# A change to a kernel

A Trainium2 kernel in raw Bass. Each change is traced through the code before it is run; then its result is given, and at the end why.

## The inputs

From the reference program:

~~~python
D_MODEL = 1024
BATCH = 1
SEQ = 512
DEPTH = 2
CHUNK = 64
N_META = 16
Q_BLOCK = 128
EPS = 1e-5
N_A_LAYERS = DEPTH // 2
N_B_LAYERS = DEPTH - N_A_LAYERS
DIFF_HEAD_DIM = 64
DIFF_HEADS = D_MODEL // (2 * DIFF_HEAD_DIM)
DIFF_V_DIM = 2 * DIFF_HEAD_DIM
ROPE_THETA = 500000.0
ROT_DIM = DIFF_HEAD_DIM // 4
MLA_HEADS = D_MODEL // 64
MLA_NOPE = 64
MLA_ROPE = 32
MLA_V = 64
Q_LORA = 3 * D_MODEL // 8
KV_LORA = D_MODEL // 4
MLA_ROPE_THETA = 10000.0
D_FF = 128 * ((8 * D_MODEL // 3 + 127) // 128)
CONV_W = 3
DEPTH_2 = 1
CONV_WIDTH = D_MODEL
CONV_K = 3
HEAD_DIM = 64
N_Q_HEADS = 8
N_KV_HEADS = 2
GQA_GROUP = N_Q_HEADS // N_KV_HEADS
WINDOW = 128
BLOCK = WINDOW
ROPE_THETA_2 = 10000.0
Q_WIDTH = N_Q_HEADS * HEAD_DIM
KV_WIDTH = N_KV_HEADS * HEAD_DIM
D_FF_2 = 2816
FFN_CONV_K = 3
IN_SIZES = (CONV_WIDTH, CONV_WIDTH, CONV_WIDTH, Q_WIDTH, KV_WIDTH, KV_WIDTH, D_MODEL, D_MODEL)
IN_WIDTH = sum(IN_SIZES)
IN_SPLITS = tuple(int(c) for c in np.cumsum(IN_SIZES)[:-1])
def setup_inputs(seed=0):
    out = dict(first_inputs(seed))
    for name, value in second_inputs(seed + 1).items():
        if name != "x":
            out[name + "_2"] = value
    return out
def setup_inputs(seed=0):
    import zlib
    import numpy as np
    out = dict(_drawn_inputs(seed))
    spreads = {}
    factors = {'kv_norm': 8.0,
     'kv_a_norm': 8.0,
     'b_attn_norm': 8.0,
     'b_q_a_norm': 8.0,
     'ffn_conv_b': 7.058,
     'norm_mix_w_2': 2.924,
     'b_attn_out_2': 44.136,
     'sinks_2': 43.346,
     'norm_ffn_w_2': 13.546,
     'ffn_conv_b_2': 18.775,
     'norm_final_w_2': 8.3,
     'b_in_2': 3.637}
    for name, (base, spread) in spreads.items():
        noise = np.random.default_rng([zlib.crc32(name.encode()), seed]).standard_normal(out[name].shape)
        drawn = base * np.exp(spread * noise) if base else spread * noise
        out[name] = __import__('jax').numpy.asarray(drawn.astype(out[name].dtype))
    for name, factor in factors.items():
        out[name] = (out[name] * factor).astype(out[name].dtype)
    return out
~~~

## The kernel

This version passes the check below. Parts that the changes do not touch are left out, as marked.

~~~python
from collections import namedtuple
from contextlib import ExitStack
import numpy as np
import concourse.bass as bass
from concourse import mybir
F32 = mybir.dt.float32
F32R = mybir.dt.float32r
I32 = mybir.dt.int32
ALU = mybir.AluOpType
ACT = mybir.ActivationFunctionType
AX = mybir.AxisListType
P = 128
# ... lines 13 to 83 left out
def down_phases():
    found, s = {}, 0
    for layer, (j, tl, T, g0) in enumerate(((J_F0, TL_F0, T1, G_F0), (J_F1, TL_F1, T2, G_F1), (J_F2, TL_F2, T2, G_F2))):
        if layer == 2:
            found["gates"] = Down(s, None, J_GT, TL_GT, T2, None, TILES_G // 2)
# ... lines 89 to 96 left out
DOWNS = down_phases()
C_A11, C_S1, C_S2, C_A12, C_S3, C_S4, C_A22 = range(7)
CHUNK = HW // 2
SUM_AT = {C_S3: 0, C_S4: 1}
SUM_BANK = {C_S1: 6, C_S2: 7}
RAW_AT = {C_A12: 0, C_A11: 1, C_A22: 2}
SUM_STEP = {C_S1: 2, C_S2: 3, C_S4: 3, C_S3: 4}
CHUNK_ORDER = [(0, C_A11), (0, C_S1), (0, C_A12), (0, C_S2), (1, C_A11), (0, C_S3), (0, C_S4)]
CHUNK_ORDER += [(p, c) for p in range(1, TILES_G // 2) for c in range(C_A22) if (p, c) not in CHUNK_ORDER]
def ring(j):
    return (j + 2 * sum(d.n // FAST_PAIRS for d in DOWNS.values() if d.j < j)) % 4
def chunk_slot(d, p, c):
    return (2 * ring(d.j) + 7 * p + c) % 8
def after_down(j):
    return j in [d.j + 2 * d.n for d in DOWNS.values()]
# ... lines 112 to 173 left out
def program(nc, x_t, stream, params, positions, out):
    tabs_dram = nc.inline_tensor(rotary_tables(), "rotary_tables").ap()
    consts_dram = nc.inline_tensor(shape_constants(), "shape_constants").ap()
    with ExitStack() as ctx:
# ... lines 178 to 534 left out
        def lo_at(d, p, c):
            if c == C_A22:
                return lo_ready, d.j + 2 * p + 2
            if c in (C_S1, C_S2):
                return chunk_lo_dve, 8 * d.s + 2 * p + c
            return chunk_lo, 16 * d.s + 4 * p + {C_A11: 1, C_A12: 2, C_S3: 3, C_S4: 4}[c]
# ... lines 541 to 600 left out
        def _(pool):
# ... lines 602 to 642 left out
            for d in DOWNS.values():
                lo_parts(begun, d.j)
                for c in (C_A11, C_A12, C_S3, C_S4):
                    lo_chunk(d, 0, c)
                lo_chunk(d, 1, C_A11), lo_chunk(d, 0, C_A22)
                for p in range(1, d.n):
                    for c in (C_A11, C_A12, C_S3, C_S4, C_A22)[p == 1:]:
# ... lines 650 to 661 left out
        def _(pe):
# ... lines 663 to 736 left out
            def form(d, c, q):
                H = d.T // 2
                if d.f is None and c in (C_S2, C_S3, C_A22):
                    n = (C_S2, C_S3, C_A22).index(c)
                    return gate_hi[:, q, n, :], gate_low(q)[:, n, :]
                if c in (C_S2, C_S3, C_A22):
                    n = (C_S2, C_S3, C_A22).index(c)
                    return form_hi[:, q, n, 0:H], form_lo[:, q, n, 0:H]
                k = 2 * q + (1 if c in (C_A12, C_S4) else 0)
                cols = slice(H, 2 * H) if c in (C_S1, C_S4) else slice(0, H)
# ... lines 747 to 749 left out
            def product(d, p, c, q0=0, q1=4):
                a, b, cc = pair_banks(p)
                bank = {C_A12: a, C_S1: b, C_S4: b}[c] if c in (C_A12, C_S1, C_S4) else cc
                if not q0:
                    pe.wait_ge(*lo_at(d, p, c))
                    if c == C_A11 and p > 1:
                        pe.wait_ge(tile_taken, d.tl + 2 * p - 2)
                    if c == C_S1:
                        pe.wait_ge(tile_taken, d.tl + (2 * p - 2 if p > 1 else p - 1))
                    if c == C_S2:
                        pe.wait_ge(u_copied, 8 * d.s + 2 * p + 1)
                    if c == C_S3:
                        pe.wait_ge(u_copied, 8 * d.s + 2 * p + 2)
                    if c == C_S4:
# ... lines 764 to 766 left out
                opens = c in (C_A11, C_S1, C_A12)
                out_ap, slot = ps[:, bank, 0:d.T // 2], chunk_slot(d, p, c)
                for q in range(q0, q1):
                    if p == 0:
                        if d.f is None and c in (C_S2, C_S3, C_A22):
                            pe.wait_ge(xf_ready, q + 1)
                        elif d.f is None:
                            pe.wait_ge(xs_ready, 2 * q + (2 if c in (C_A12, C_S4) else 1))
                        elif c in (C_S2, C_S3, C_A22):
                            pe.wait_ge(form_ready, 5 * d.f + q + (2 if c == C_A22 and q == 3 else 1))
                        else:
                            pe.wait_ge(g_ready, d.g0 + 2 * q + (2 if c in (C_A12, C_S4) else 1))
# ... lines 779 to 785 left out
            def down(d):
                product(d, 0, C_A11), product(d, 0, C_S1)
                product(d, 0, C_A12, 0, 3), product(d, 0, C_S2, 0, 3), product(d, 1, C_A11, 0, 2)
                product(d, 0, C_A12, 3), product(d, 0, C_S2, 3), product(d, 1, C_A11, 2)
                product(d, 0, C_S3), product(d, 0, C_S4), product(d, 0, C_A22)
# ... lines 791 to 793 left out
            def ffn(j, tl, x0, g0, T, norm, Tn=None, layer=0):
                Tn = Tn or T
                for n, g in enumerate(GROUPS):
# ... lines 797 to 799 left out
                    if (layer, n) in DOWNS:
                        down(DOWNS[layer, n])
# ... lines 802 to 1231 left out
            down(DOWNS["gates"])
# ... lines 1233 to 1240 left out
        def _(dve):
# ... lines 1242 to 1321 left out
            def weight_sum(d, p, c):
                j, b, steps = d.j + 2 * p, p % 2, 16 * d.s + 4 * p
                a11, a12, a21, a22 = [raw_chunk(d, p, n) for n in (1, 0, 3, 2)]
                s1, s2 = [ps[:, SUM_BANK[c], 0:CHUNK] for c in (C_S1, C_S2)]
                s3, s4 = sums_of(d)[:, b, 0, :], sums_of(d)[:, b, 1, :]
                if c == C_S1:
                    dve.wait_ge(*raw_loaded_at(j))
                    dve.wait_ge(*raw_loaded_at(j + 1))
                    wait(dve, chunk_lo_dve, 8 * d.s + 2 * p)
                    V.tensor_tensor(s1, a21, a22, ALU.subtract).then_inc(sum_step, 1)
                elif c == C_S2:
                    dve.wait_ge(sum_step, steps + 1)
                    V.tensor_tensor(s2, a11, s1, ALU.subtract).then_inc(sum_step, 1)
                elif c == C_S4:
                    wait(dve, chunk_lo, 16 * d.s + 4 * (p - 1))
                    dve.wait_ge(sum_step, steps + 2)
                    V.tensor_tensor(s4, a12, s2, ALU.subtract).then_inc(sum_step, 1)
                else:
                    V.tensor_tensor(s3, a21, a11, ALU.subtract).then_inc(sum_step, 1)
            def weight_sums(d, p):
                for c in (C_S1, C_S2, C_S4, C_S3):
                    weight_sum(d, p, c)
# ... lines 1344 to 1348 left out
            def products_taken(d, p):
# ... lines 1350 to 1353 left out
                if 0 < p < d.n - 1:
                    weight_sums(d, p + 1)
                dve.wait_ge(*used_at(d, p, C_S1))
                V.tensor_tensor(last, ps[:, b, 0:H], last, ALU.add).then_inc(post_step, 1)
                def seventh_added():
                    dve.wait_ge(*used_at(d, p, C_S3))
                    dve.wait_ge(*post_at(d, p, 1))
                    V.tensor_tensor(last, ps[:, cc, 0:H], last, ALU.add).then_inc(post_step, 1)
                if not p:
                    weight_sum(d, 1, C_S1), weight_sum(d, 1, C_S2)
                    seventh_added()
                    weight_sum(d, 1, C_S4), weight_sum(d, 1, C_S3)
                if p:
                    seventh_added()
                if p + 1 < d.n:
                    sum_low(d, p + 1, C_S1), sum_low(d, p + 1, C_S2)
                dve.wait_ge(u_copied, 8 * d.s + 2 * p + 2)
                V.tensor_tensor(upper, upper, sq[:, p % 2, 0:2 * H], ALU.add).then_inc(post_step, 1)
                dve.wait_ge(*used_at(d, p, C_S4))
# ... lines 1373 to 1486 left out
            def ffn(j, tl, layer, g0, T, norm, norm_next, gain=None, x0=0, Tn=None):
# ... lines 1488 to 1490 left out
                for n, g in enumerate(GROUPS):
                    d = DOWNS[layer, n] if (layer, n) in DOWNS else None
                    if d:
                        def early(m):
                            if m == g - 2:
                                weight_sum(d, 0, C_S1)
                        def between(m):
                            if m == g - 2:
                                weight_sum(d, 0, C_S2), weight_sum(d, 0, C_S4)
                            if m == g - 1:
                                sum_low(d, 0, C_S1), sum_low(d, 0, C_S2)
                        for m in range(g):
                            ffn_pair(j + 2 * m, tl + 2 * m, m, f + m, layer, g0 + m, T, Tn, 0, d,
                                     lambda: early(m), lambda: between(m))
                            if m == g - 2:
                                weight_sum(d, 0, C_S3)
# ... lines 1507 to 1913 left out
                        window_output(u)
                    if m == unit2_at(u) + 1:
                        window_scores(u)
                if m < TILES_C:
                    dve.wait_ge(half_done, J_C + m + 1)
                    wait(dve, y_ready, m - 1)
                    V.tensor_tensor(y_val[:, m % 2, :], result(J_C + m, T2), r_c, ALU.mult).then_inc(tile_taken, 1)
                for u in range(8):
                    if m == unit2_at(u) + 1:
                        window_probs(u)
                if 2 <= m < 2 + KD:
                    hm = h[:, m - 2, META:T1]
                    V.scalar_tensor_tensor(hm, hm, pcol("final_norm", m - 2), r[:, 0:T2], ALU.mult,
                                           ALU.mult).then_inc(h2_ready, 1)
                if m - 1 in (0, 2, 3, 4, 5):
                    rotate2(m - 1)
                jj, part = divmod(m - 1 - 6, 3)
                if 0 <= jj < KD and part:
                    mix(jj, part == 1)
            def gate_operands(q):
                values = y_val[:, 0:2, :]
                pair = slice(2 * q, 2 * q + 2)
                wait(dve, xs_ready, 2 * q)
                wait(dve, xf_ready, q)
                V.tensor_tensor(values, x_hi[:, pair, 0:T2].bitcast(F32), x_lo[:, pair, 0:T2].bitcast(F32),
                                ALU.add).then_inc(xs_step, 1)
                dve.wait_ge(xs_step, 5 * q + 1)
                left, right = slice(0, HT), slice(HT, T2)
                even, odd = y_val[:, 0, :], y_val[:, 1, :]
                V.tensor_tensor(even[:, left], even[:, left], r_c[:, left], ALU.mult).then_inc(xs_step, 1)
                V.tensor_tensor(gate_even, even[:, right], r_c[:, right], ALU.mult).then_inc(xs_step, 1)
                dve.wait_ge(xs_step, 5 * q + 3)
                V.tensor_tensor(even[:, right], gate_even, even[:, left], ALU.subtract).then_inc(xs_step, 1)
                V.tensor_tensor(odd, odd, r_c, ALU.mult).then_inc(xs_step, 1)
                dve.wait_ge(xs_step, 5 * q + 5)
                V.tensor_tensor(gate_temp[:, 0, :], odd[:, right], even[:, right], ALU.add).then_inc(xf_step, 1)
                V.tensor_tensor(gate_temp[:, 1, :], odd[:, right], gate_even, ALU.add).then_inc(xf_step, 1)
                dve.wait_ge(xf_step, 3 * q + 1)
                V.tensor_tensor(gate_temp[:, 2, :], odd[:, left], gate_temp[:, 0, :], ALU.subtract).then_inc(xf_step, 1)
                for e in range(2):
                    dve.wait_ge(xs_hi_done, 2 * q + e + 1)
                    V.tensor_tensor(x_lo[:, 2 * q + e, 0:T2], y_val[:, e, :], x_hi[:, 2 * q + e, 0:T2].bitcast(F32),
                                    ALU.subtract).then_inc(xs_ready, 1)
                dve.wait_ge(xf_hi_done, q + 1)
                V.tensor_tensor(gate_low(q), gate_temp, gate_hi[:, q, :, :].bitcast(F32),
                                ALU.subtract).then_inc(xf_ready, 1)
            def attention_operand(g):
                parts(o2[:, g, :], x_hi[:, 2 * g, 0:T2], x_lo[:, 2 * g, 0:T2], xh_done, X_AO + g, x_ready)
            def gates_taken(d, p):
                a, b, cc = pair_banks(p)
                last = gate_last[:, p % 2, :]
                if 0 < p < d.n - 1:
                    weight_sums(d, p + 1)
                dve.wait_ge(*used_at(d, p, C_S1))
                if p > 1:
                    dve.wait_ge(tile_taken, d.tl + 2 * p - 2)
                V.tensor_copy(last, ps[:, b, 0:HT]).then_inc(post_step, 1)
                def seventh_added():
                    dve.wait_ge(*used_at(d, p, C_S3))
                    dve.wait_ge(*post_at(d, p, 1))
                    V.tensor_tensor(last, ps[:, cc, 0:HT], last, ALU.add).then_inc(post_step, 1)
                if p == 0:
                    weight_sums(d, 1)
                if p == d.n - 1:
                    attention_operand(0), attention_operand(1)
                seventh_added()
                if p + 1 < d.n:
                    sum_low(d, p + 1, C_S1), sum_low(d, p + 1, C_S2)
                dve.wait_ge(u_copied, 8 * d.s + 2 * p + 2)
                dve.wait_ge(*used_at(d, p, C_S4))
                V.tensor_tensor(cut(y_val[:, p % 2, :], T1), ps[:, a:a + 2, 0:HT],
                                cut(sq[:, p % 2, 0:T2], T1), ALU.add).then_inc(post_step, 2)
                if 0 < p <= KD // 2:
                    pair = slice(2 * p - 2, 2 * p)
                    dve.wait_ge(tile_taken, d.tl + 2 * p)
                    V.tensor_tensor(mixed[:, pair, :], mixed[:, pair, :], gate_c[:, pair, 0:T2],
                                    ALU.mult).then_inc(mixed_step, 1)
                if p == d.n - 1:
                    attention_operand(2), attention_operand(3)
            dve.wait_ge(half_done, J_CO)
# ... lines 1994 to 2003 stand in the diff
            dve.wait_ge(mixed_step, KD // 2)
            dve.wait_ge(tile_taken, TL_AO)
            def merged_low(m):
                dve.wait_ge(gh_done, G_MX + m + 1)
                V.tensor_tensor(g_lo[:, m, 0:T2], merged[m % 2], g_hi[:, m, 0:T2].bitcast(F32),
                                ALU.subtract).then_inc(g_ready, 1)
            for m in range(KD):
                if m % 2:
                    dve.wait_ge(half_done, J_AO + m // 2 + 1)
                else:
                    dve.wait_ge(first_of_two_done, m // 2 + 1)
                V.scalar_tensor_tensor(y_val[:, m % 2, :], result(J_AO + m, T2), pcol("b_attn_out", m),
                                       gate(KD + m), ALU.add, ALU.mult).then_inc(tile_taken, 1)
                if m:
                    merged_low(m - 1)
                dve.wait_ge(tile_taken, TL_AO + m + 1)
                wait(dve, g_ready, G_MX + m - 1)
                V.tensor_tensor(merged[m % 2], y_val[:, m % 2, :], mixed[:, m, :], ALU.add).then_inc(merge_step, 1)
            merged_low(KD - 1)
            dve.wait_ge(h2_ready, KD)
            residual(J_MX, TL_MX, T2, N_F2, "norm_ffn2", X_F2)
            ffn(J_F2, TL_F2, 2, G_F2, T2, N_F2, N_FIN2)
        @block.scalar
        def _(act):
            A = nc.scalar
            act.dma_start(par[:, :], params).then_inc(par_loaded, 16)
            def log_exp_tables():
                A.preload_act_table_set("natural_log_exp_and_others")
            def hi_part(j, i=0, stride=4):
                if isinstance(j, int) and j >= HALVES:
                    return
                act.wait_ge(raw_loaded[j % 4], 16 * (j // 4 + 1) + 4 * stride * i)
                wait(act, half_done, j - 3 + stride * i)
                A.activation(w_hi[:, ring(j), :], w_raw[:, j % 4, :], ACT.Copy).then_inc(hi_ready, 1)
            def hi_after(d, m):
                j = d.j + 2 * d.n + m
                act.wait_ge(*raw_loaded_at(j))
                act.wait_ge(*free_at(d, 7 * d.n + 2 * m))
                act.wait_ge(*free_at(d, 7 * d.n + 2 * m + 1))
                A.activation(w_hi[:, ring(j), :], w_raw[:, j % 4, :], ACT.Copy).then_inc(hi_ready, 1)
            def hi_chunk(d, p, c):
                if c in SUM_STEP:
                    act.wait_ge(sum_step, 16 * d.s + 4 * p + SUM_STEP[c])
                else:
                    act.wait_ge(*raw_loaded_at(d.j + 2 * p + (1 if c == C_A22 else 0)))
                act.wait_ge(*free_at(d, 7 * p + c))
                A.activation(chunks_hi[:, chunk_slot(d, p, c), :], chunk_source(d, p, c), ACT.Copy
                             ).then_inc(*((hi_ready, 2) if c == C_A22 else (chunk_hi, 1)))
            def keep(d, p, n):
                act.wait_ge(*used_at(d, p, (C_A11, C_S2)[n]))
                if p > 1:
                    act.wait_ge(*post_at(d, p - 2, kept_step(p - 2)))
                A.activation(kept(d, p, n), ps[:, pair_banks(p)[2], 0:d.T // 2], ACT.Copy).then_inc(u_copied, 1)
            def down(d, hidden):
                hi_chunk(d, 1, C_A11), hi_chunk(d, 0, C_A22)
                keep(d, 0, 0)
                q, H, jj = FAST_PAIRS - 1, d.T // 2, 2 * FAST_PAIRS - 1
                act.wait_ge(hid_step, hidden)
                A.activation(g_hi[:, jj, 0:2 * H], hid[:, 0:2 * H], ACT.Copy).then_inc(gh_done, 1)
                x = forms[:, 0:3 * H].rearrange("p (n t) -> p n t", n=3)
                for n0, n1, count in ((0, 2, 2), (2, 3, 3)):
                    act.wait_ge(form_step, 12 * d.f + 3 * q + count)
                    A.activation(form_hi[:, q, n0:n1, 0:H], x[:, n0:n1, :], ACT.Copy).then_inc(form_hi_done, 1)
                keep(d, 0, 1), keep(d, 1, 0)
                for c in range(1, 7):
                    hi_chunk(d, 1, c)
                hi_chunk(d, 2, 0)
                for p in range(1, FAST_PAIRS - 1):
                    keep(d, p, 1)
                    for c in range(1, 7):
                        hi_chunk(d, p + 1, c)
                    if p + 2 < FAST_PAIRS:
                        hi_chunk(d, p + 2, 0)
                    keep(d, p + 1, 0)
                hi_after(d, 0)
                keep(d, FAST_PAIRS - 1, 1)
                hi_after(d, 1), hi_after(d, 2)
            def square(src, k, sq0, taken, steps, T, i=0):
                act.wait_ge(*taken)
                wait(act, *steps)
# ... lines 2084 to 2139 left out
            def ffn(j, tl, layer, T, norm, norm_next, Tn=None):
                f, pair0, Tn = 0, FF * layer, Tn or T
                for n, g in enumerate(GROUPS):
# ... lines 2143 to 2145 left out
                    d = DOWNS[layer, n] if (layer, n) in DOWNS else None
# ... lines 2147 to 2163 left out
                    if d:
                        hi_part(d.j - 1)
                        convolved(g - 2)
                        hi_chunk(d, 0, C_A11), hi_chunk(d, 0, C_S1)
                        hi_chunk(d, 0, C_S2), hi_chunk(d, 0, C_A12)
                        convolved(g - 1, 0, lambda: (hi_chunk(d, 0, C_S3), hi_chunk(d, 0, C_S4)))
                    j, tl, f = j + 2 * g, tl + 2 * g, f + g
                    if layer == 0 and n == len(GROUPS) - 1:
                        act.wait_ge(half_done, DOWNS[0, 1].j + KD)
                        act.dma_start(cos_t, tabs_dram[2]).then_inc(tab2_loaded, 16)
                        act.dma_start(sin_t, tabs_dram[3]).then_inc(tab2_loaded, 16)
                    if layer == 1 and n == len(GROUPS) - 1:
                        act.wait_ge(half_done, DOWNS[1, 1].j + KD)
# ... lines 2177 to 2418 left out
            for hd in range(HEADS_B):
                head_b(hd)
            act.wait_ge(o_taken_b, 5 * HEADS_B)
            act.dma_start(pos_i, positions).then_inc(pos_loaded, 16)
            residual(J_BO, TL_BO, T3, N_BO)
            ffn(J_F1, TL_F1, 1, T3, N_BO, N_FIN1, Tn=T2)
            for m in range(TILES_C):
                hi_part(J_C + m + 3)
                if m == 0:
                    inverse_rms(N_FIN1, D, T2, r)
                    inverse_rms(N_MIX, D, T2, r2, mean=mean2)
                for u in range(8):
                    if m == unit2_at(u) + 3:
                        act.wait_ge(t2_done, u + 1)
                        wait(act, pv2_done, u)
                        kb = 0 if u % 4 else 1
                        A.activation(pt2[:, kb:, :], ps[:, 6 + kb:8, :], ACT.Copy).then_inc(pt2_ready, 1)
                    if m == unit2_at(u) + 1:
                        k0 = 0 if u % 4 else P
                        act.wait_ge(max2_step, 4 * u + 4)
                        for i in range(4):
                            last = A.activation(prob2[:, i, k0:], prob2[:, i, k0:], ACT.Exp, bias=neg2[:, i:i + 1],
                                                accum_out=sum2[:, i:i + 1])
                        last.then_inc(exp2_done, 1)
                        A.activation(sink_exp, sink_arg, ACT.Exp).then_inc(sink_done, 1)
                if m == 4:
                    act.wait_ge(vt2_done, 1)
                    A.activation(v2, ps[:, 3, :].rearrange("p (b n) -> p b n", b=4), ACT.Copy).then_inc(v2_ready, 1)
                jj, part = divmod(m - 6, 3)
                if 0 <= jj < KD and part == 2:
                    act.wait_ge(mix_step, 4 * jj + 1)
                    act.wait_ge(pads_set, 1)
                    A.activation(mix_conv, mix_pad[:, 0:T2], ACT.Copy, scale=pcol("conv_mix", jj)
                                 ).then_inc(mix_start, 1)
                if m == 0:
                    dst = cc_val
                elif m == 1:
                    dst = vt2
                elif m < 6:
                    dst = q2[:, m - 2, :]
                else:
                    dst = (cc_val, cx_val, cb_val)[part]
                    if m == 6:
                        act.wait_ge(k2q2_ready, 1)
                    wait(act, mix_step, 4 * jj - 3 if part < 2 else 4 * jj)
                act.wait_ge(tile_taken, TL_C + m + 1)
                A.activation(dst, y_val[:, m % 2, :], ACT.Identity, bias=pcol("b_in", m)).then_inc(y_ready, 1)
            d = DOWNS["gates"]
            def take_mixed(m):
                act.wait_ge(half_done, J_CO + m + 1)
                A.activation(mixed[:, m, :], result(J_CO + m, T2), ACT.Copy).then_inc(tile_taken, 1)
            def gate_high(q):
                for e in range(2):
                    act.wait_ge(xs_step, 5 * q + e + 4)
                    A.activation(x_hi[:, 2 * q + e, 0:T2], y_val[:, e, :], ACT.Copy).then_inc(xs_hi_done, 1)
            def gate_form_high(q):
                act.wait_ge(xf_step, 3 * q + 3)
                A.activation(gate_hi[:, q, :, :], gate_temp, ACT.Copy).then_inc(xf_hi_done, 1)
            def sigmoid(n, cols, src):
                return A.activation(gate(n)[:, cols], src, ACT.Sigmoid, bias=pcol("b_in", TILES_C + n))
            def last_gate(p):
                act.wait_ge(*post_at(d, p, 2))
                sigmoid(2 * p + 1, slice(HT, T2), gate_last[:, p % 2, :])
            def upper_gate(p):
                act.wait_ge(*post_at(d, p, 4))
                sigmoid(2 * p, slice(0, T2), y_val[:, p % 2, :])
            def lower_gate(p):
                act.wait_ge(*used_at(d, p, C_A22))
                sigmoid(2 * p + 1, slice(0, HT), ps[:, pair_banks(p)[2], 0:HT]).then_inc(tile_taken, 2)
            A.preload_act_table_set("sigmoid_and_others")
            hi_part(J_CO + 3)
            take_mixed(0)
            hi_part(J_CO + 4)
            gate_high(0), gate_form_high(0)
            take_mixed(1)
            hi_part(J_CO + 5)
            take_mixed(2)
            hi_part(J_CO + 6)
            gate_high(1), gate_form_high(1)
            take_mixed(3)
# ... lines 2499 to 2509 stand in the diff
            hi_chunk(d, 1, C_A11), hi_chunk(d, 0, C_A22)
            act.wait_ge(xf_ready, 4)
            keep(d, 0, 0), keep(d, 0, 1)
            for p in range(d.n - 1):
                keep(d, p + 1, 0) if p == 0 else keep(d, p, 1)
                for c in range(1, C_A22):
                    hi_chunk(d, p + 1, c)
                last_gate(p)
                hi_chunk(d, p + 1, C_A22)
                upper_gate(p)
                if p + 2 < d.n:
                    hi_chunk(d, p + 2, C_A11)
                lower_gate(p)
                if p:
                    keep(d, p + 1, 0)
            p = d.n - 1
            hi_after(d, 0)
            keep(d, p, 1)
            hi_after(d, 1), hi_after(d, 2)
            last_gate(p), upper_gate(p), lower_gate(p)
            for m in range(KD):
                if m % 2 == 0:
                    hi_part(J_AO + m // 2 + 3)
                act.wait_ge(merge_step, m + 1)
                A.activation(g_hi[:, m, 0:T2], merged[m % 2], ACT.Copy).then_inc(gh_done, 1)
            log_exp_tables()
            residual(J_MX, TL_MX, T2, N_F2)
            ffn(J_F2, TL_F2, 2, T2, N_F2, N_FIN2)
            for m, ready, count in ((4, fin_ready, 10), (0, fin_pool, 4)):
                act.wait_ge(ready, count)
                act.dma_start(out[:, m:m + 2, HALVES_OF_T[1]], h[:, m:m + 2, token_half(1)]).then_inc(stored, 16)
def pack_half(*blocks):
    out = np.zeros((P, HW), np.float32)
    for n, b in enumerate(blocks):
        out[:b.shape[0], n * P:n * P + b.shape[1]] = b
    return out
def column_tiles(w, cols=None):
    rows = w.shape[0] // P
    return [pack_half(*(w[k * P:(k + 1) * P, c:c + P] for k in range(rows)))
            for c in (range(0, w.shape[1], P) if cols is None else cols)]
def ffn_halves(w_in, w_out, layer):
    halves, f0 = [], 0
    for n, g in enumerate(GROUPS):
        for f in range(f0, f0 + g):
            halves += column_tiles(w_in, (f * P, (FF + f) * P))
        rows = w_out[f0 * P:(f0 + g) * P]
        if (layer, n) in DOWNS:
            rows = rows.reshape(g // 2, 2, P, D)[:, ::-1].transpose(1, 0, 2, 3).reshape(g * P, D)
        halves += column_tiles(rows)
        f0 += g
    return halves
def head_order2():
    return [16 * (n // 32) + n % 16 + (32 if n % 32 >= 16 else 0) for n in range(64)]
def input_columns2():
    cb, cc, cx, q, k, v, gc, ga = 0, 1024, 2048, 3072, 3584, 3712, 3840, 4864
    perm = np.array(head_order2())
    cols = [np.concatenate([k + perm, k + 64 + perm])]
    cols.append(v + np.arange(P))
    cols += [np.concatenate([q + 64 * (2 * t) + perm, q + 64 * (2 * t + 1) + perm]) for t in range(4)]
    for t in range(KD):
        cols += [o + P * t + np.arange(P) for o in (cc, cx, cb)]
    cols += [o + P * t + np.arange(P) for o in (gc, ga) for t in range(KD)]
    return np.concatenate(cols)
def weight_stream(i):
    qkv = i["a_w_qkv"][0]
    halves = []
    for hd in range(HEADS_A):
        blocks = [qkv[k * P:(k + 1) * P, D * part + P * hd:D * part + P * hd + P]
                  for part in (1, 0, 2) for k in range(KD)]
        halves += [pack_half(*blocks[6 * n:6 * n + 6]) for n in range(4)]
    halves += column_tiles(i["a_w_o"][0])
    halves += ffn_halves(i["ffn_w_in"][0], i["ffn_w_out"][0], 0)
    dkv = i["kv_w_dkv"]
    rope_key = np.zeros((D, P), np.float32)
    rope_key[:, NOPE:QB] = dkv[:, KKV * P:]
    halves += column_tiles(dkv, range(0, KKV * P, P)) + column_tiles(rope_key) + column_tiles(i["b_w_dq"][0])
    ukv, uq = i["kv_w_ukv"], i["b_w_uq"][0]
    keys = ukv.reshape(KKV * P, HEADS_B, 2, NOPE)[:, :, 0]
    halves += list(np.ascontiguousarray(ukv.reshape(KKV, P, HEADS_B, 2, NOPE)[:, :, :, 1]).reshape(KKV, P, D))
    queries = uq.reshape(KQ * P, HEADS_B, QB)
# ... lines 2590 to 2647 left out
~~~

## The check

Each version is built for the chip and then run in the instruction-level simulator with its race detector on. The run must end, and the outputs must be finite and agree with the reference within bounds. A version can fail by a data race, a semaphore race, a deadlock, NaN or inf, wrong values, a read of memory that it has not written, or a refusal by the build. The simulator fills memory that was never written with NaN and refuses most reads of bytes that still belong to an earlier tile.

## Change 1, to the kernel above

~~~diff
--- before.py
+++ after.py
@@ -1994,10 +1994,12 @@
             dve.wait_ge(o2_taken, 8)
             dve.wait_ge(y_ready, TILES_C)
             dve.wait_ge(h2_ready, KD)
-            for q in range(4):
+            d = DOWNS["gates"]
+            for q in range(3):
                 gate_operands(q)
-            d = DOWNS["gates"]
-            weight_sums(d, 0)
+            weight_sum(d, 0, C_S1), weight_sum(d, 0, C_S2)
+            gate_operands(3)
+            weight_sum(d, 0, C_S4), weight_sum(d, 0, C_S3)
             sum_low(d, 0, C_S1), sum_low(d, 0, C_S2)
             for p in range(d.n):
                 gates_taken(d, p)
@@ -2499,11 +2501,10 @@
             hi_part(J_CO + 7)
             gate_high(2), gate_form_high(2)
             take_mixed(4)
-            hi_chunk(d, 0, C_A11)
+            hi_chunk(d, 0, C_A11), hi_chunk(d, 0, C_S1)
             take_mixed(5)
+            hi_chunk(d, 0, C_S2), hi_chunk(d, 0, C_A12)
             gate_high(3), gate_form_high(3)
-            hi_chunk(d, 0, C_S1)
-            hi_chunk(d, 0, C_S2), hi_chunk(d, 0, C_A12)
             take_mixed(6)
             hi_chunk(d, 0, C_S3), hi_chunk(d, 0, C_S4)
             take_mixed(7)
~~~

### Trace

1. Hunks in order.
 - DVE stream: `d = DOWNS["gates"]` moves up. `gate_operands` runs for q = 0..2, then `weight_sum` C_S1 and C_S2, then `gate_operands(3)`, then C_S4 and C_S3. Touched: PSUM banks 6 and 7 (`SUM_BANK`), `sums_of(d)`, `y_val`, `x_lo`, `gate_temp`; semaphores `sum_step`, `xs_step`, `xf_step`, `xs_ready`, `xf_ready`.
 - ACT stream: `hi_chunk(d, 0, C_S1)` moves to before `take_mixed(5)`. `hi_chunk` of C_S2 and C_A12 moves to before `gate_high(3), gate_form_high(3)`. Touched: `chunks_hi` slots, `chunk_hi`, and waits on `sum_step`, `raw_loaded`, `free_at`.

2. DVE, sum order. The old `weight_sums(d, 0)` emitted C_S1, C_S2, C_S4, C_S3, and the new text keeps that order. With base B = 16*d.s, each `weight_sum` increments `sum_step` by 1: C_S1 gives B+1, C_S2 gives B+2, C_S4 gives B+3, C_S3 gives B+4. The inner waits are B+1 for C_S2 and B+2 for C_S4. Both are met by earlier instructions on the same engine, so the sums alone are consistent.

3. Is `d` defined where it is first used on DVE? The assignment now stands before the q loop, ahead of all four sums, and `gate_operands` does not use `d`. The name is sound.

4. Can `weight_sum(d, 0, C_S1)` start early? It waits for `raw_loaded_at(d.j)` and `raw_loaded_at(d.j + 1)`, and on `chunk_lo_dve` at 8*d.s. On ACT, `hi_part(J_CO + 7)` already precedes `gate_high(2)`, ahead of the moved calls. The loader and the Pool side of the raw slots are in left-out lines, so nothing is claimed about them.

5. ACT, C_S1. `hi_chunk` waits `sum_step >= 16*d.s + 4*p + SUM_STEP[c]`. For p = 0 and C_S1 that is B+2. DVE reaches B+2 after C_S2, before `gate_operands(3)`. DVE first needs `gate_operands(0..2)`, whose waits are `xs_hi_done` up to 6 and `xf_hi_done` up to 3. ACT issues `gate_high(0..2)` and `gate_form_high(0..2)` before this point. The C_S1 move therefore has its producer in time.

6. ACT, C_S2. Does its wait stop at the sum's own increment, B+2? The table reads `SUM_STEP = {C_S1: 2, C_S2: 3, C_S4: 3, C_S3: 4}`, so C_S2 waits for B+3. That is one step past its own production: B+3 is the increment of C_S4, the DVE reader of bank 7. So `hi_chunk(d, 0, C_S2)` requires C_S4 to have completed.

7. Where is C_S4 on DVE now? It stands after `gate_operands(3)`. Inside that call, for e = 0: `dve.wait_ge(xs_hi_done, 2 * q + e + 1)` = 7, and for e = 1 it is 8. Later comes `dve.wait_ge(xf_hi_done, q + 1)` = 4.

8. Who raises `xs_hi_done` to 7? `gate_high(q)` adds 2 per call: 2, 4, 6 after q = 0, 1, 2. The seventh comes from `gate_high(3)` on ACT. In the new text that call follows `hi_chunk(d, 0, C_S2), hi_chunk(d, 0, C_A12)` in the ACT stream.

9. The cycle by hand. ACT stands at `wait sum_step >= B+3` with `xs_hi_done` = 6. DVE has `sum_step` = B+2, runs `gate_operands(3)` up to its final subtracts, and stands at `xs_hi_done >= 7`. Each needs an instruction queued behind the other's wait. ACT and VectorE queues are strict FIFO, as the Trainium skill's tensor engine page states, and the waits sit in each stream's program order, so neither can step over.

10. Could another source lift `sum_step` to B+3? The printed increments are all in `weight_sum`, four per pair. The waits of later pairs, B + 4*p + ..., count exactly those four, so an extra increment would break the numbering. Pair 1 sums come from `gates_taken(d, 0)`, later on DVE. The old text escaped the cycle because ACT ran `gate_high(3)` before C_S1 and C_S2, while DVE ran all of `gate_operands` before the sums.

11. Remaining places. `hi_chunk(d, 0, C_A12)` waits only on raw data and a free slot, but sits behind the stuck C_S2. C_S3 and C_S4 wait for B+4 and B+3, after `gate_high(3)`, and would have been consistent. PSUM banks 6 and 7 are written earlier relative to PE work. The preceding DVE wait `y_ready, TILES_C` still stands, while the PE lines using those banks here are left out.

12. Weighing. The cycle of steps 6 to 9 depends on no timing: it is met on every schedule once both engines arrive. A race over banks 6 and 7 remains only an unseen possibility. The forecast is that ACT and DVE wait on each other for ever just before the gates phase.

Verdict before the run: it deadlocks (chance of passing: 2 in 100).

### Result

The version deadlocked.

~~~text
DeadlockException: Deadlock detected!
simulate(): machine quiescent with 22 timeline(s) still parked — deadlock:
  core 0 I-11852: parked on SemWait { wait: SyncWait { sync_type: semaphore, id: 211, ant_name: Some("xs_ready"), wait_mode: sem_ge_imm, wait_value: Some(7), wait_reg: None }, receive_overhead_ns: 29 }
  core 0 I-19164: parked on SemWait { wait: SyncWait { sync_type: semaphore, id: 210, ant_name: Some("xs_hi_done"), wait_mode: sem_ge_imm, wait_value: Some(7), wait_reg: None }, receive_overhead_ns: 7 }
  core 0 I-23211: parked on SemWait { wait: SyncWait { sync_type: semaphore, id: 226, ant_name: Some("sum_step"), wait_mode: sem_ge_imm, wait_value: Some(67), wait_reg: None }, receive_overhead_ns: 4 }
  core 0 I-24228: parked on SemWait { wait: SyncWait { sync_type: semaphore, id: 121, ant_name: Some("lo_ready"), wait_mode: sem_ge_reg, wait_value: None, wait_reg: Some("SP_tmp_94") }, receive_overhead_ns: 0 }
  core 0 I-754: parked on SemWait { wait: SyncWait { sync_type: semaphore, id: 227, ant_name: Some("chunk_hi"), wait_mode: sem_ge_imm, wait_value: Some(100), wait_reg: None }, receive_overhead_ns: 35 }
[cut]
~~~

## Trying a fix

Steps 6 to 9 found it: `sum_step` 67 is B+3 with B = 64, the ACT wait of C_S2; `xs_hi_done` 7 is DVE inside `gate_operands(3)`. The message is cut. `gate_high(3)` must precede C_S2, whose wait protects bank 7; C_A12 follows, keeping the `chunk_hi` order.

~~~diff
--- before.py
+++ after.py
@@ -2504,6 +2504,6 @@
             hi_chunk(d, 0, C_A11), hi_chunk(d, 0, C_S1)
             take_mixed(5)
+            gate_high(3), gate_form_high(3)
             hi_chunk(d, 0, C_S2), hi_chunk(d, 0, C_A12)
-            gate_high(3), gate_form_high(3)
             take_mixed(6)
             hi_chunk(d, 0, C_S3), hi_chunk(d, 0, C_S4)
~~~

ACT now needs only B+2 before `gate_high(3)`, and DVE gives it before `gate_operands(3)`. That call then finds its `xs_hi_done` and `xf_hi_done` counts, so C_S4 reaches B+3 for C_S2. The DVE split and the earlier C_S1 chunk stay. The count and order of chunks are the old ones. The remaining risk is the early use of banks 6 and 7 or of the chunk slot, some of whose other users are left out. It weighs little. Chance of passing: 90 in 100.

The patched version passed the check.

The run confirms that the cycle is gone and that the early C_S1 and C_S2 sums and the early C_S1 chunk pass the simulator; the patched version was not run on a chip. The patch cures the fault. It gives up rounding C_S2 and C_A12 ahead of `gate_high(3)`. Moving C_S4 before `gate_operands(3)` on DVE would also break the cycle, but it is untried and `sums_of` is left out.

## Why change 1 failed

The rule comes from the code: two in-order streams must not each wait for an increment queued behind the other's wait. Before the change, both streams finished their q = 3 work up to `gate_form_high(3)` before the sums and the chunks made from them. A chip would hang too: the Trainium skill's debugging page names an unsatisfiable set of semaphore waits as a usual cause of kernel-level hangs (not run).

The trace in hindsight. The forecast was right. Step 6 decided it, by seeing that C_S2 waits one increment past its own sum; steps 7 to 9 closed the cycle. Steps 4 and 11 left the raw-slot loader and the PE use of banks 6 and 7 open, since those lines are left out. The patched version keeps the new DVE order and the early C_S1, so the simulator finds no fault in either there; the chip is not run. The step 5 finding that C_S1 at B+2 is met in time agrees with ACT parking at 67, not 66.

To carry over. When work on two in-order engines is interleaved anew, take each wait's value and find the exact instruction that makes that increment, which may be a later reader of the buffer and not its producer. Then check that nothing before it on its engine waits for something queued behind the first wait.
